# A change to a kernel

A Trainium2 kernel in Tile. Each change is traced through the code before it is run; then its result is given, and at the end why.

## The inputs

From the reference program:

~~~python
D_MODEL = 1024
BATCH = 1
SEQ = 256
DEPTH = 1
CHUNK = 64
Q_BLOCK = 128
EPS = 1e-6
FOX_HEADS = 4
FOX_DIM = 128
GDN_HEADS = 4
GDN_DK = 128
GDN_DV = 128
GDN_CONV = 4
SB_HEADS = 4
SB_DIM = 128
MEM_TOKENS = 256
MEM_HEADS = 4
MEM_DIM = 128
D_FF = 2816
FFN_CONV = 3
N_BRANCH = 3
FOX_W = FOX_HEADS * FOX_DIM
GDN_KW = GDN_HEADS * GDN_DK
GDN_VW = GDN_HEADS * GDN_DV
SB_W = SB_HEADS * SB_DIM
MEM_W = MEM_HEADS * MEM_DIM
IN_SPLITS = (
    FOX_W, FOX_W, FOX_W, FOX_HEADS,
    GDN_KW, GDN_KW, GDN_VW, GDN_HEADS, GDN_HEADS, GDN_VW,
    SB_W, SB_W, SB_W,
    N_BRANCH * D_MODEL,
)
N_IN = sum(IN_SPLITS)
D_MIX = D_MODEL
N_ATTN_HEADS = 8
ATTN_HEAD_DIM = 64
D_ATTN = N_ATTN_HEADS * ATTN_HEAD_DIM
D_POOL = D_MIX - D_ATTN
POOL_WINDOWS = (2, 4, 8, 16)
N_POOL_GROUPS = len(POOL_WINDOWS)
POOL_GROUP_DIM = D_POOL // N_POOL_GROUPS
D_IN = 3 * D_ATTN + D_POOL
MOBA_BLOCK = 256
MOBA_TOPK = 3
Q_CHUNK = 32
N_MEM = 256
XA_HEADS = 4
XA_HEAD_DIM = D_MODEL // XA_HEADS
def setup_inputs(seed=0):
    out = dict(first_inputs(seed))
    for name, value in second_inputs(seed + 1).items():
        if name != "x":
            out[name + "_2"] = value
    return out
def setup_inputs(seed=0):
    import zlib
    import numpy as np
    out = dict(_drawn_inputs(seed))
    spreads = {}
    factors = {'norm_mix': 3.277,
     'fox_qnorm': 8.0,
     'fox_knorm': 8.0,
     'gdn_onorm': 6.936,
     'gate_bias': 8.0,
     'norm_xq': 8.0,
     'norm_mem': 8.0,
     'mq_norm': 8.0,
     'mk_norm': 8.0,
     'norm_ffn': 12.602,
     'ffn_conv_b': 24.774,
     'ffn1_pre_g_2': 64.0,
     'ffn1_post_g_2': 64.0,
     'mix_pre_g_2': 48.081,
     'pool_scale_2': 56.432,
     'mix_post_g_2': 54.945,
     'xa_pre_g_2': 8.0,
     'mem_g_2': 6.633,
     'xa_post_g_2': 63.22,
     'ffn2_pre_g_2': 64.0,
     'ffn2_post_g_2': 64.0}
    for name, (base, spread) in spreads.items():
        noise = np.random.default_rng([zlib.crc32(name.encode()), seed]).standard_normal(out[name].shape)
        drawn = base * np.exp(spread * noise) if base else spread * noise
        out[name] = __import__('jax').numpy.asarray(drawn.astype(out[name].dtype))
    for name, factor in factors.items():
        out[name] = (out[name] * factor).astype(out[name].dtype)
    return out
~~~

## The kernel

This version passes the check below. Parts that the changes do not touch are left out, as marked.

~~~python
import numpy as np
import concourse.bass as bass
import concourse.tile as tile
from concourse import mybir
F32 = mybir.dt.float32
F32R = mybir.dt.float32r
AF = mybir.ActivationFunctionType
ALU = mybir.AluOpType
AX = mybir.AxisListType
PSUM = bass.MemoryType.PSUM
P = 128
T = 256
D = 1024
DFF = 2816
NFF = DFF // P
# ... lines 16 to 33 left out
LIMIT = {"s2": 6, "pat": 5, "s1": 3, "row": 4}
SLACK = 0.15
LN_EXP = "natural_log_exp_and_others"
# ... lines 37 to 39 left out
        out[name] = (n, w)
        n += w
    return out, n
VEC, NVEC = columns((
    ("eps1", 1), ("eps128", 1), ("eps4", 1), ("sgn", 1), ("rowbias", 1), ("alog", 1), ("norm_mix", 8),
    ("ones", P),
# ... lines 46 to 52 stand in the diff
))
NVEC0 = VEC["ones"][0]
CON, NCON = columns((
    ("ident", P), ("rst", T), ("m1l", P), ("u1", P), ("uinc", P),
    ("y2", 64), ("y4", 64), ("y8", 64), ("y16", 64), ("y32", 64),
    ("negtri", P), ("negones", P), ("sb01", P), ("sbneg", 384),
    ("foxm", 384), ("alibi", 384), ("cnt", 4 * 16),
))
def const_tables():
    c = np.zeros((P, NCON), np.float32)
    def put(name, a):
        o, w = CON[name]
        c[:, o:o + w] = np.asarray(a, np.float32).reshape(P, w)
    i = np.arange(P)
    r, q = i[:, None], i[None, :]
    put("ident", r == q)
    rst = np.zeros((P, T))
    rst[0:4] = 1
    rst[64:68] = (np.arange(T) % 64 != 0)[None]
# ... lines 72 to 79 left out
    put("negones", -np.ones((P, P)))
    put("sb01", r < q)
    strict = np.where(r < q, 0.0, NEG)
    put("sbneg", np.concatenate([strict, np.zeros((P, P)), strict], 1))
    inc = np.where(q <= r, 0.0, NEG)
    put("foxm", np.concatenate([inc, np.zeros((P, P)), inc], 1))
    rel0 = np.where(q <= r, q - r, NEG)
    put("alibi", np.concatenate([rel0, (q - r) - P, rel0], 1))
    t = np.arange(16)
    put("cnt", np.broadcast_to(np.stack([1.0 / np.minimum(t + 1, w) for w in (2, 4, 8, 16)])
                               .astype(np.float32)[None], (P, 4, 16)))
    return c
class Pace:
# ... lines 93 to 110 left out
    def cells(ap):
        row = ap.ap[0][0]
        lo = ap.offset % row if row else 0
        hi = lo + sum(s * (n - 1) for s, n in list(ap.ap)[1:])
        return ap.tensor.name, lo // 64, hi // 64
    def ready(self, *aps):
        t = 0.0
        for ap in aps:
            n, a, b = self.cells(ap)
            d = self.due.get(n, {})
            t = max([t] + [d.get(i, 0.0) for i in range(a, b + 1)])
        return t
    def issue(self, eng, op, args, kwargs):
        aps = [a for a in list(args) + list(kwargs.values()) if hasattr(a, "tensor")]
        if eng == "dma":
            out = args[0]
            n = 1
            for _, w in list(out.ap):
# ... lines 129 to 132 left out
        else:
            size = lambda a: int(np.prod([w for _, w in list(a.ap)[1:]]))
            n = max(size(a) for a in aps) if aps else 0
            cols = sum(1 for a in aps[1:] if size(a) == 1 and n > 1)
            start = max(self.free[eng], self.ready(*aps[1:]) + self.HOP if len(aps) > 1 else 0.0)
# ... lines 138 to 152 left out
            if aps:
# ... lines 154 to 161 left out
        if kwargs.get("accum_out") is not None:
            outs.append(kwargs["accum_out"])
# ... lines 164 to 168 left out
        for a in aps:
# ... lines 170 to 187 left out
    def tile(self, key, bufs, t):
        ring = self.rings.setdefault(key, [])
        if len(ring) >= bufs and key[1] in ("wh", "wl", "raw", "pmm", "sq", "rb"):
            self.base[t.tensor.name] = self.used.get(ring[-bufs], 0.0) + self.HOP
        ring.append(t.tensor.name)
        return t
class Tiles:
    def __init__(self, pace, pool, bufs):
        self.pace, self.pool, self.bufs = pace, pool, bufs
    def tile(self, shape, dt, tag=None, bufs=None, name=None):
        kw = {k: v for k, v in (("tag", tag), ("bufs", bufs)) if v is not None}
        return self.pace.tile((id(self), tag or name), bufs or self.bufs, self.pool.tile(shape, dt, name=name, **kw))
# ... lines 200 to 211 left out
class Act:
    def __init__(self, K, nk, tag):
        n4 = (nk + 3) // 4
        self.his = [K.a4(F32R, tag) for _ in range(n4)]
        self.los = [K.a4(F32R, tag) for _ in range(n4)]
# ... lines 217 to 224 left out
class Job:
    def __init__(self, loads, ncols, act, done, kind="a", ready=None, rev=False, kper=None):
# ... lines 227 to 229 left out
        self.kind = kind
        self.ready = ready
        self.name = loads[0]
        self.ps = None
# ... lines 234 to 236 left out
        for name, c, nk in loads:
            kb = 0
            while kb < nk:
                ka, kb = kb, min(nk, kb + (kper.pop(0) if kper else 1024 // ncols))
                self.pieces.append({"src": (name, c, ka * ncols, kb * ncols), "k": (k0 + ka, k0 + kb), "job": self})
            k0 += nk
        if rev:
# ... lines 244 to 248 left out
class Stream:
    def __init__(self, K):
        self.K = K
# ... lines 252 to 254 left out
        self.ld = self.sp = 0
        self.loading = self.busy = False
        self.pcs = []
    def spawn(self, gen):
        th = Thread(gen)
        self.threads.append(th)
        self.advance(th)
        return th
# ... lines 263 to 272 left out
        while any(t in self.threads for t in ths):
# ... lines 274 to 301 left out
        self.pcs = []
# ... lines 303 to 319 left out
    def start_of(self, pc):
        job = pc["job"]
        act = job.act.v
        ks = range(*pc["k"])
        if act is None or not all(k in act.has_hi for k in ks):
            return None
        if job not in self.begun:
# ... lines 327 to 352 left out
    def products(self, pc):
        K, job = self.K, pc["job"]
# ... lines 355 to 397 left out
class Kern:
# ... lines 399 to 404 left out
        self.live = {k: [0.0] * m for k, m in LIMIT.items()}
    def nm(self, s):
        self.n += 1
        return f"{s}_{self.n}"
    def V(self, name, j=0):
        o, _ = VEC[name]
# ... lines 411 to 414 left out
    def C(self, name):
        o, w = CON[name]
        return self.con[:, o:o + w]
    def a4(self, dt=F32, tag="a4"):
        bufs = {"a4": 12, "g": 12, "sg": 2}[tag]
        return self.p["a"].tile([P, 4, T], dt, tag=tag, bufs=bufs, name=self.nm(tag))
    def g4(self):
        return self.a4(F32, "g")
    def room(self, **n):
        for k, m in n.items():
            while True:
                t = sorted(self.live[k])
                if len(t) >= m and t[m - 1] <= self.nc.now + SLACK:
                    break
                yield t[m - 1] if len(t) >= m else None
    def drop(self, **n):
        for k, m in n.items():
            self.live[k] += [self.nc.last + self.nc.HOP] * m
# ... lines 433 to 443 left out
    def tiny(self, w):
        return self.p["tiny"].tile([P, w], F32, tag=f"tiny{w}", name=self.nm("tiny"))
    def pmm(self):
        return self.p["pmm"].tile([P, 2, T], F32, tag="pmm", name=self.nm("pmm"))
    def pat(self):
        t = self.take("pat")
        return self.nc.begin(self.p["pat"].tile([P, 512], F32, tag="pat", name=self.nm("pat")), t)
    def mm(self, out, lhsT, rhs, start, stop):
        return self.nc.tensor.matmul(out, lhsT, rhs, start=start, stop=stop, skip_group_check=True)
    def tt(self, out, a, b, op, eng=None):
        (eng or self.nc.vector).tensor_tensor(out, a, b, op=op)
    def table(self, name):
        self.nc.scalar.preload_act_table_set(name)
    def load_weight(self, pc):
        name, c, a, b = pc["src"]
        raw = self.p["raw"].tile([P, 1024], F32, tag="raw", name=self.nm("raw"))
        pc["raw"] = raw[:, :b - a]
        self.nc.sync.dma_start(pc["raw"], self.w[name][c][:, a:b])
    def split_weight(self, pc):
        _, _, a, b = pc["src"]
# ... lines 464 to 467 left out
        self.nc.vector.tensor_tensor(lo, pc["raw"], hi.bitcast(F32), op=ALU.subtract)
        pc["hl"] = hi, lo
    def new_act(self, nk, tag="a4"):
        return Act(self, nk, tag)
# ... lines 472 to 490 left out
        q = self.p["sq"].tile([P, 2, T], F32, tag="sq", name=self.nm("sq"))
# ... lines 492 to 502 left out
    def sq_rows(self, st, box, eps="eps1", scale=1.0 / D, urgent=False, col=False):
        nc = self.nc
        while st["adds"] or not (urgent or "last" in st):
            yield
        yield nc.ready(st["acc"] if urgent else st["last"])
        yield from self.room(s1=1)
        one = self.s1()
        if urgent:
            nc.gpsimd.tensor_tensor(one, st["acc"][:, 0, :], st["acc"][:, 1, :], op=ALU.add)
            while "last" not in st:
                yield
            parts = [one, st["last"][:, 0, :], st["last"][:, 1, :]]
        else:
            nc.gpsimd.tensor_tensor(st["acc"], st["acc"], st["last"], op=ALU.add)
            nc.gpsimd.tensor_tensor(one, st["acc"][:, 0, :], st["acc"][:, 1, :], op=ALU.add)
            parts = [one]
            yield
        yield from self.room(pat=1)
        ps = self.pat()
        for i, a in enumerate(parts):
            if i == 1:
                yield nc.ready(a)
            self.mm(ps[:, :T], self.ones(), a, i == 0, i == len(parts) - 1)
        w = T
        if col:
            for t in range(2):
                for i, a in enumerate(parts):
                    self.mm(ps[:, T + t:T + t + 1], a[:, t * P:t * P + P], self.ones()[:, 0:1],
                            i == 0, i == len(parts) - 1)
            w = T + 2
        self.drop(s1=1)
        yield
        rb = self.p["rb"].tile([P, T + 2], F32, tag="rb", name=self.nm("rb"))
        nc.scalar.activation(rb[:, :w], ps[:, :w], AF.Ln, scale=scale, bias=self.V(eps))
        nc.scalar.activation(rb[:, :w], rb[:, :w], AF.Exp, scale=-0.5)
        self.drop(pat=1)
        box.v = rb
    def headnorm(self, src, dst, g, scale, eps, a=0, b=4):
        nc = self.nc
        js = [slice(i, i + 2) for i in range(a, b, 2)]
        yield from self.room(s2=len(js))
# ... lines 544 to 563 left out
    def rb2(self, rb, n=2):
        return rb[:, None, 0:T].to_broadcast([P, n, T])
    def softmax_pv(self, src, kind, causal, scale, vs, outs):
# ... lines 567 to 578 left out
        yield from self.room(s2=1)
        pr = self.s2().rearrange("p a b -> p (a b)")
        sm = self.tiny(2)
        for qb, o, w in segs:
            nc.scalar.activation(pr[:, o:o + w], src[:, o:o + w], AF.Exp, bias=mx[:, qb:qb + 1],
                                 scale=scale, accum_out=sm[:, qb:qb + 1])
# ... lines 585 to 590 left out
        yield from self.room(pat=1)
        pt = self.pat()
# ... lines 593 to 595 left out
                nc.tensor.transpose(pt[:, d:d + P], pr[:, o + kb * P:o + kb * P + P], self.C("ident"))
        self.drop(s2=1)
        yield
        yield from self.room(s2=1)
# ... lines 600 to 605 left out
        self.drop(pat=1)
        yield
        yield from self.room(pat=1)
# ... lines 609 to 614 left out
        self.drop(s2=1)
# ... lines 616 to 620 left out
        self.drop(pat=1)
def fox_head(K, h, q, k, v, crow, y):
    nc = K.nc
    yield from K.room(pat=1)
    ps = K.pat()
# ... lines 626 to 630 left out
    yield from K.room(s2=1)
    t = K.s2().rearrange("p a b -> p (a b)")[:, :384]
    nc.vector.scalar_tensor_tensor(t, ps[:, :384], P ** -0.5, K.C("foxm"), op0=ALU.mult, op1=ALU.add)
    K.drop(pat=1)
# ... lines 635 to 643 left out
    yield from K.room(pat=1)
    ps = K.pat()
# ... lines 646 to 649 left out
    yield from K.room(s2=2)
    e, sp = flat(K.s2()), flat(K.s2())
    nc.scalar.activation(e, z, AF.Abs)
    nc.scalar.activation(e, e, AF.Exp, scale=-1.0)
    nc.scalar.activation(e, e, AF.Ln, bias=1.0)
# ... lines 655 to 661 left out
    K.drop(s2=2)
    yield
    yield from K.room(s2=1)
    a = flat(K.s2())
    K.tt(a, z, K.C("sbneg"), ALU.add)
    K.drop(pat=1)
# ... lines 668 to 670 left out
    yield from K.room(pat=1)
# ... lines 672 to 674 left out
    K.drop(s2=1)
# ... lines 676 to 678 left out
    yield from K.room(pat=1)
    ps = K.pat()
# ... lines 681 to 692 left out
    yield from K.room(pat=1)
    ps = K.pat()
# ... lines 695 to 697 left out
    yield from K.room(s2=1)
    t = K.s2().rearrange("p a b -> p (a b)")[:, :384]
    nc.vector.scalar_tensor_tensor(t, K.C("alibi"), 2.0 ** -(hh + 1), ps[:, :384], op0=ALU.mult, op1=ALU.add)
    K.drop(pat=1)
# ... lines 702 to 708 left out
    yield from K.room(pat=1)
    ps = K.pat()
# ... lines 711 to 724 left out
    K.drop(pat=1)
class Gdn:
    def __init__(self, K):
        self.K = K
        self.gated = False
    def rows(self, ps, rb):
        K, nc = self.K, self.K.nc
# ... lines 732 to 745 left out
        K.drop(row=1)
        nc.vector.tensor_scalar(v[R], v[R], m[R], None, op0=ALU.mult)
        nc.vector.tensor_tensor_scan(c[R], K.C("rst")[R], v[R], 0.0, ALU.mult, ALU.add)
        K.drop(row=1)
# ... lines 750 to 752 left out
        G = slice(64, 68)
# ... lines 754 to 761 left out
    def gates(self):
        K, nc = self.K, self.K.nc
        c, tl, v8 = self.c, self.tl, self.v8
        ident = K.C("ident")
        yield from K.room(pat=1)
# ... lines 767 to 771 left out
        K.drop(row=1)
        yield
        cols = K.p["tiny"].tile([P, 4, 4, 2], F32, tag="cols", bufs=1, name=K.nm("cols"))
        pcv = pc.rearrange("p (a t m) -> p a m t", a=2, t=2)
        lb, gc, be, tail = (cols[:, i] for i in range(4))
# ... lines 777 to 779 left out
        K.drop(pat=1)
        nc.vector.tensor_tensor(be, lb, gc, op=ALU.add)
        yield
        ecol = K.p["tiny"].tile([P, 4, 4, 2], F32, tag="ecol", bufs=1, name=K.nm("ecol"))
# ... lines 784 to 786 left out
        yield from K.room(pat=1)
# ... lines 788 to 793 left out
        self.egl = K.p["tiny"].tile([P, 4, 4], F32, tag="egl", bufs=1, name=K.nm("egl"))
        nc.scalar.activation(self.egl, pg[:, :16].rearrange("p (h n) -> p h n", h=4), AF.Exp)
        K.drop(pat=1)
# ... lines 797 to 822 left out
        K.drop(row=1)
# ... lines 824 to 833 left out
        K, nc = self.K, self.K.nc
# ... lines 835 to 843 left out
    def main(self, q, k, v, done):
        K, nc, v8 = self.K, self.K.nc, self.v8
        ident = K.C("ident")
# ... lines 847 to 851 left out
        def tokens(src, t):
            yield nc.ready(src)
            yield from K.room(pat=1)
            pt = K.pat()
# ... lines 856 to 859 left out
            cb = lambda col: col[:, :, t:t + 1].to_broadcast([P, 4, P])
# ... lines 861 to 863 left out
            else:
                nc.vector.tensor_tensor(vb4[:, :, t, :], p4, cb(self.eb), op=ALU.mult)
            K.drop(pat=1)
# ... lines 867 to 869 left out
        sides = [K.st.spawn(tokens(*x)) for x in ((k, 0), (k, 1), (v, 0), (v, 1))]
        LT, M, MT, attn = self.Eb, self.Em, self.Eu, self.Ec
        for j in range(2):
            for rhs, outs in ((k, (M, MT, LT)), (q, (attn,))):
                yield nc.ready(rhs)
                yield from K.room(pat=1)
# ... lines 876 to 883 left out
                K.drop(pat=1)
        idb = ident[:, None, :].to_broadcast([P, 8, P])
# ... lines 886 to 891 left out
        def turned(m8, mt8, s):
            odd = lambda a: a.rearrange("p i (b two s) -> p (i b) two s", two=2, s=s)[:, :, 1, :]
            pts = []
            for j in range(2):
                yield from K.room(pat=1)
                pts.append(K.pat())
                for i in range(4):
                    nc.tensor.transpose(pts[j][:, i * P:i * P + P], m8[:, 4 * j + i, :], ident)
            yield
            for j in range(2):
                nc.scalar.activation(odd(mt8[:, 4 * j:4 * j + 4, :]),
                                     odd(pts[j].rearrange("p (i m) -> p i m", i=4)), AF.Copy)
                K.drop(pat=1)
        lt8, m8, mt8 = v8(LT), v8(M), v8(MT)
        for s in (2, 4, 8, 16, 32):
            halves = lambda a: a.rearrange("p i (b two s) -> p i b two s", two=2, s=s)
            flat = lambda a: a.rearrange("p i b s -> p (i b) s")
            Y = K.g4()
            y8 = v8(Y)
            nc.gpsimd.memset(flat(halves(y8)[:, :, :, 1, :]), 0.0)
            yield from K.room(pat=1)
# ... lines 913 to 916 left out
            if s > 2:
                side = K.st.spawn(turned(m8, mt8, s // 2))
            yield nc.ready(py)
            msk = K.C(f"y{s}").rearrange("p (b s) -> p b s", s=s)
            msk = msk[:, None].to_broadcast([P, 8, 64 // s, s])
            nc.vector.tensor_tensor(halves(y8)[:, :, :, 0, :], py.rearrange("p (i b s) -> p i b s", i=8, s=s), msk,
                                    op=ALU.mult)
            K.drop(pat=1)
            yield
            pv = lambda a: a.rearrange("p (i s) -> p i s", s=s)
            while side in K.st.threads:
                yield
            yield nc.ready(y8, mt8)
            yield from K.room(pat=1)
# ... lines 931 to 943 left out
            K.drop(pat=1)
            yield
        while any(t in K.st.threads for t in sides):
            yield
        U, WT = K.g4(), K.g4()
        vb8, kb8 = v8(vb), v8(kbe)
        for j in range(2):
            yield nc.ready(vb, kbe, MT)
            yield from K.room(pat=2)
# ... lines 953 to 957 left out
            nc.scalar.activation(f2(U, j), pu, AF.Copy)
            nc.vector.tensor_copy(f2(WT, j), pw)
            K.drop(pat=2)
        yield nc.ready(U, WT)
        done.add("inverse")
        O = K.g4()
        vn = K.g4().rearrange("p h (t m) -> p h t m", t=2)
        U4 = U.rearrange("p h (t m) -> p h t m", t=2)
        S = None
        for n in range(4):
# ... lines 968 to 971 left out
            if S is not None:
                vnew = vn[:, :, t, :]
                yield from K.room(pat=1)
# ... lines 975 to 977 left out
                if n < 3:
                    yield from K.room(s2=1)
                    Sn = K.s2().rearrange("p a b -> p (a b)")
                    g4 = self.egl[:, :, n:n + 1].to_broadcast([P, 4, P])
                    nc.gpsimd.tensor_tensor(Sn.rearrange("p (h m) -> p h m", h=4),
                                            S.rearrange("p (h m) -> p h m", h=4), g4, op=ALU.mult)
# ... lines 984 to 986 left out
                K.drop(pat=1)
                yield nc.ready(vn[ps, :, t, :])
            if n < 3:
                yield from K.room(pat=1)
# ... lines 991 to 993 left out
            yield from K.room(pat=1)
# ... lines 995 to 1000 left out
            if n < 3:
                yield nc.ready(pS)
                if S is None:
                    yield from K.room(s2=1)
                    Sn = K.s2().rearrange("p a b -> p (a b)")
                    nc.vector.tensor_copy(Sn, pS)
                else:
                    nc.vector.tensor_tensor(Sn, Sn, pS, op=ALU.add)
                    K.drop(s2=1)
                K.drop(pat=1)
                S = Sn
            yield nc.ready(po)
            nc.scalar.activation(O[:, :, cs], po[:, :256].rearrange("p (h m) -> p h m", h=4), AF.Copy)
            K.drop(pat=1)
# ... lines 1015 to 1017 left out
        K.drop(s2=1)
# ... lines 1019 to 1021 left out
def model(K, aps):
    nc = K.nc
    p = K.p
    st = K.st = Stream(K)
# ... lines 1026 to 1029 left out
    def job(loads, ncols, act, cb, **kw):
        jobs.append(Job(loads, ncols, act, cb, **kw))
# ... lines 1032 to 1035 left out
    held = set()
    def free_half(j, box):
        return lambda: None if j in held or box.v is None else nc.ready(box.v)
    def wait(*names):
        while not all(n in done for n in names):
            yield
    def group(name, n, cb):
        left = [n]
        def f(ps, j):
            cb(ps, j)
            done.add(f"{name}.{j}")
            left[0] -= 1
            if left[0] == 0:
                done.add(name)
# ... lines 1050 to 1053 left out
    def fm(w, c0, n, act, rb, dst, name, scale=None, **kw):
        def put(ps, j):
            if scale is None:
                K.tt(dst(2 * j), ps[0], K.rb2(rb.v), ALU.mult)
            else:
                for i in range(2):
                    nc.vector.scalar_tensor_tensor(dst(2 * j)[:, i, :], ps[0][:, i, :], scale, rb.v[:, 0:T],
                                                   op0=ALU.mult, op1=ALU.mult)
        g = group(name, n, put)
        def one(j, **kw):
            job([(w, c0 + j, 8)], 256, act, lambda ps: g(ps, j), ready=known(rb), **kw)
        return one
    def tm(w, c0, n, act, rb, dst, name, **kw):
        def put(ps, j):
            for t in range(2):
                nc.scalar.activation(dst(j)[:, t, :], ps[0][:, t, :], AF.Copy, scale=rb.v[:, T + t:T + t + 1])
        g = group(name, n, put)
        def one(j):
            job([(w, c0 + j, 8)], 256, act, lambda ps: g(ps, j), kind="b", ready=known(rb), **kw)
        return one
    class Lazy:
        def __init__(self, make):
            self.make, self.t = make, None
        def __call__(self):
            if self.t is None:
                self.t = self.make()
            return self.t
    def pair_of(*lz):
# ... lines 1082 to 1087 stand in the diff
        def part(q, m):
            if nact.v is None:
                nact.v = K.new_act(8)
            xs = x[:, m:m + 2, :]
            K.tt(xs, xs, q, ALU.add)
            yield
            for e in range(2):
                K.split_hi(nact.v, m + e, x[:, m + e, :], K.V(gain, m + e))
            yield
            for e in range(2):
                K.split_lo(nact.v, m + e, x[:, m + e, :], K.V(gain, m + e))
            yield from K.sq_add(sq, xs)
        def cb(ps, j):
            if not begun:
                begun.append(j)
                K.table(LN_EXP)
                st.spawn(K.sq_rows(sq, rb, col=col))
            st.spawn(part(ps[0], 2 * j))
        for j in range(n):
            job(loads_of(j), 256, act, lambda ps, j=j: cb(ps, j))
# ... lines 1108 to 1114 stand in the diff
        xs = lambda n: x[:, 2 * n:2 * n + 2, :]
# ... lines 1116 to 1124 stand in the diff
            def finish(n):
                for i in range(2):
                    K.split_hi(a, 2 * n + i, x[:, 2 * n + i, :], K.V(next_gain, 2 * n + i))
                yield
# ... lines 1129 to 1150 stand in the diff
                fm, xm = fs(0)[:, m, :], x[:, m, :]
                K.tt(fm, fm, r.v[:, 0:T], ALU.mult)
                K.tt(xm, xm, fm, ALU.add)
            yield nc.ready(x[:, 0, :])
            st.spawn(finish(0))
            scaled(1)
            for n in range(1, 4):
                added(n)
                yield nc.ready(xs(n))
                st.spawn(finish(n))
        def part(q, n):
            for i in range(2):
                m = 2 * n + i
                nc.scalar.activation(f[m // 4]()[:, m % 4, :], q[:, i, :], AF.Copy, scale=K.V(post_g, m))
            yield from K.sq_add(sq, q)
        def cb(ps, n):
            if left[0] == 4:
                K.table(LN_EXP)
                st.spawn(K.sq_rows(sq, r, "eps4" if half else "eps1", (4.0 if half else 1.0) / D, urgent=True))
            if left[0] == 1:
                st.spawn(K.sq_add(sq, ps[0]))
                for i in range(2):
                    m = 2 * n + i
                    nc.scalar.activation(f[m // 4]()[:, m % 4, :], ps[0][:, i, :], AF.Copy, scale=K.V(post_g, m))
                st.spawn(chain())
            else:
                st.spawn(part(ps[0], n))
            left[0] -= 1
        for n in range(4):
            job(loads_of(n), 256, act, lambda ps, n=n: cb(ps, n), rev=rev)
# ... lines 1181 to 1186 stand in the diff
    K.table(LN_EXP)
    xact.v = K.new_act(8)
    def start(j):
        yield nc.ready(x[:, 2 * j, :])
        for i in range(2):
            K.split_hi(xact.v, 2 * j + i, x[:, 2 * j + i, :], K.V("norm_mix", 2 * j + i))
# ... lines 1193 to 1196 left out
    G = Gdn(K)
    gq, gk, gv = (Lazy(K.g4) for _ in range(3))
    def gdn_in(ps, i, j):
        held.add(j)
        K.tt(K.ypad[:, 2 * j:2 * j + 2, 4:260], ps[0], K.rb2(xrb.v), ALU.mult)
        def th():
            yield
            yield from G.conv(K.ypad, j, 16 * i, (gq, gk, gv)[i]())
            held.discard(j)
            if i == 2 and j == 1:
                K.table("silu_and_others")
                for lz in (gk, gq, gv, gz):
                    for b in range(2):
                        nc.scalar.activation(lz()[:, 2 * b:2 * b + 2, :], lz()[:, 2 * b:2 * b + 2, :], AF.Silu)
                K.table(LN_EXP)
                done.add("silu")
                st.spawn(mark(G.main(gq(), gk(), gv(), done), "gdn"))
        st.spawn(th())
    def small_in(ps):
        def th():
            yield from G.rows(ps[0], xrb.v)
            yield from G.gates()
        st.spawn(th())
    sq_, sk_, sv_ = (Lazy(K.a4) for _ in range(3))
    yc, ya, yb = Box(), Box(), Box()
    def make(box, n, tag="a4"):
# ... lines 1223 to 1230 stand in the diff
    gz = Lazy(K.g4)
    jz = fm("w_in", 6, 2, xact, xrb, pair_of(gz), "gz")
    def jg(i, j):
        job([("w_in", 2 * i + j, 8)], 256, xact, lambda ps: gdn_in(ps, i, j), ready=free_half(j, xrb))
    jq(0, kper=KP0)
    job([("w_small", 0, 8)], 128, xact, small_in, ready=known(xrb))
# ... lines 1237 to 1249 left out
    def stick_pair(j):
        yield from wait(f"sv.{j}", "silu")
        y = make(yc, 4)
        for h in (2 * j, 2 * j + 1):
            yield from turn(stick_head(K, h, sq_(), sk_(), tok(sv_), y))
            done.add(f"stick{h}")
    heads = [0]
    def turn(gen):
        while heads[0] >= HEADS:
# ... lines 1259 to 1263 left out
    def gates(b):
        sg = [Lazy(lambda: K.a4(tag="sg")) for _ in range(2)]
        sgb[b] = sg
        left = [4]
        dst = pair_of(*sg)
        def cb(ps, j):
            K.tt(dst(2 * j), ps[0], K.rb2(xrb.v), ALU.mult)
            left[0] -= 1
            if left[0] == 2:
                done.add(f"raw{b}0")
            if left[0] == 0:
                done.add(f"raw{b}")
                done.add(f"raw{b}1")
        for j in range(4):
            job([("w_in", 20 + 4 * b + j, 8)], 256, xact, lambda ps, j=j: cb(ps, j), ready=known(xrb))
    def sigmoids(b, parts, *after):
        for ms in parts:
            yield from wait(f"raw{b}{ms[-1] // 4}", *after)
            sg = sgb[b]
            yield nc.ready(*(sg[m // 4]()[:, m % 4, :] for m in ms))
            K.table("sigmoid_and_others")
            for m in ms:
                s = sg[m // 4]()[:, m % 4, :]
                nc.scalar.activation(s, s, AF.Sigmoid, bias=K.V("gate_bias", 8 * b + m))
            K.table(LN_EXP)
            done.update(f"gate{b}{m // 4}" for m in ms)
    mixed = [Lazy(K.a4) for _ in range(2)]
    mact = Box()
    def mix(w, y, b, first, last):
        dm = pair_of(*mixed)
        left = [4]
        def part(q, n):
            if last and mact.v is None:
                mact.v = K.new_act(8)
            dg, d = sgb[b][n // 4]()[:, n % 4:n % 4 + 2, :], dm(n)
            if first:
                K.tt(d, q, dg, ALU.mult)
            else:
                K.tt(dg, q, dg, ALU.mult)
                if not last:
                    yield
                K.tt(d, d, dg, ALU.add, None if last else nc.gpsimd)
# ... lines 1306 to 1315 left out
        for c in range(4):
            job([(w, c, 4)], 256, y, lambda ps, c=c: st.spawn(part(ps[0], 2 * c)),
                ready=lambda c=c: nc.ready(sgb[b][c // 2]()) if f"gate{b}{c // 2}" in done else None)
    gates(2)
    fq, fk, fv = (Lazy(K.a4) for _ in range(3))
    jq = fm("w_in", 14, 2, xact, xrb, pair_of(fq), "fq")
    jk = fm("w_in", 16, 2, xact, xrb, pair_of(fk), "fk")
    jv = tm("w_in", 18, 2, xact, xrb, tm_of(fv), "fv")
# ... lines 1324 to 1332 left out
    def fox_pair(j):
        yield from wait(f"fq.{j}", f"fk.{j}")
        yield nc.ready(fq()[:, 2 * j:2 * j + 2, :], fk()[:, 2 * j:2 * j + 2, :])
        yield from st.join(*(K.headnorm(t(), t(), K.V(g), 1.0 / P, "eps1", 2 * j, 2 * j + 2)
                             for t, g in ((fq, "fox_qnorm"), (fk, "fox_knorm"))))
        yield from wait(f"fv.{j}")
        y = make(ya, 4)
        for h in (2 * j, 2 * j + 1):
            yield from turn(fox_head(K, h, fq(), fk(), tok(fv), G.cf, y))
            done.add(f"fox{h}")
    def yb_out():
        yield from wait("gdn")
        O = G.O
        yb.v = K.new_act(4, "g")
        yield nc.ready(O, gz())
        for h in range(0, 4, 2):
            K.tt(O[:, h:h + 2, :], O[:, h:h + 2, :], gz()[:, h:h + 2, :], ALU.mult)
# ... lines 1350 to 1356 left out
    def load_mem(name, gain, tag):
        act, rb = Box(), Box()
        def th():
            a = act.v = K.new_act(8, tag)
            s = K.sq_begin()
            st.spawn(K.sq_rows(s, rb, col=True))
            for j in range(4):
                yield from K.room(s2=1)
                src = K.s2()
                nc.sync.dma_start(src, aps[name][:, 2 * j:2 * j + 2, :])
# ... lines 1367 to 1373 left out
                K.drop(s2=1)
        return act, rb, th
    m1act, m1rb, m1load = load_mem("memT", "norm_mem", "g")
    m2act, m2rb, m2load = load_mem("memT_2", "mem_g_2", "a4")
    mk, mq, mv = Lazy(K.g4), Lazy(K.a4), Lazy(K.a4)
    def mem_k(n0, n, **kw):
        fm("w_mkv", n0, n, m1act, m1rb, lambda t: mk()[:, 2 * n0 + t:2 * n0 + t + 2, :], f"mk{n0}", **kw)(0)
    xk = [Lazy(K.a4) for _ in range(2)]
    xv = [Lazy(K.a4) for _ in range(2)]
    def xa_kv(c):
# ... lines 1384 to 1386 left out
        else:
            d = tm_of(xv[(c - 4) // 2])
# ... lines 1389 to 1392 left out
    act, rb = residual(lambda j: [("w_out", j, 8)], 4, mact, "norm_xq", weave_n=3)
    xa_kv(0)
    jq = fm("w_mq", 0, 2, act, rb, pair_of(mq), "mq")
    jv = tm("w_mkv", 2, 2, m1act, m1rb, tm_of(mv), "mv")
# ... lines 1397 to 1401 left out
    def mem_pair(j):
# ... lines 1403 to 1407 left out
        def head(h):
            yield from turn(mem_head(K, h, mq(), mk(), tok(mv), y))
            done.add(f"mem{h}")
        yield nc.ready(mq()[:, 2 * j:2 * j + 2, :], mk())
        for h in (2 * j, 2 * j + 1):
            st.spawn(head(h))
# ... lines 1414 to 1419 left out
    act, rb = residual(lambda j: [("w_mo", j, 4)], 4, ym, "norm_ffn")
    def ffn(w, act, rb, unit, name):
        h = Box()
        def cb(ps, j):
            if h.v is None:
                K.table("silu_and_others")
                h.v = K.new_act(NFF, "g")
            st.spawn(mark(unit(ps[0], j, h.v, rb.v), f"{name}{j}"))
        for j in range(NFF):
            job([(w, j, 8)], 256, act, lambda ps, j=j: cb(ps, j), ready=free_half(j % 2, rb),
# ... lines 1430 to 1433 left out
    def conv_unit(ps, j, h, r):
        yp = K.ypad[:, 2 * (j % 2):2 * (j % 2) + 2, :]
        held.add(j % 2)
        K.tt(yp[:, :, 4:260], ps, K.rb2(r), ALU.mult)
        yield
        yield from K.room(s2=1)
        u = K.s2()
        w = lambda i, k: K.V("ffn_conv", (i * NFF + j) * 3 + k)
        for i in range(2):
            nc.scalar.activation(u[:, i, :], yp[:, i, 4:260], AF.Identity, scale=w(i, 2),
                                 bias=K.V("ffn_conv_b", i * NFF + j))
# ... lines 1445 to 1452 left out
    def swiglu_unit(ps, j, h, r):
        u = K.s2()
        K.tt(u, ps, K.rb2(r), ALU.mult)
        yield
        yield from gate_unit(u, j, h)
    def gate_unit(u, j, h):
# ... lines 1459 to 1465 left out
        K.drop(s2=1)
    h = ffn("w_up", act, rb, conv_unit, "up")
    act, rb = residual(down_loads("w_down"), 4, h, "ffn1_pre_g_2")
    h = ffn("ffn1_w_up_2", act, rb, swiglu_unit, "up1")
    act, rb = post(down_loads("ffn1_w_down_2"), h, "ffn1_post_g_2", True, "mix_pre_g_2", col=True)
    xa_kv(5)
    xa_kv(6)
    q2, k2, v2 = (Lazy(K.g4) for _ in range(3))
    yact = Box()
    jq = fm("w_in_2", 0, 2, act, rb, pair_of(q2), "q2", scale=0.125)
    jk = fm("w_in_2", 2, 2, act, rb, pair_of(k2), "k2")
    jv = tm("w_in_2", 4, 2, act, rb, tm_of(v2), "v2")
    pool_left = [4]
    def moba(hh, po, ended):
# ... lines 1480 to 1483 left out
        yield from turn(moba_head(K, hh, q2(), k2(), tok(v2), po, ended))
# ... lines 1485 to 1487 left out
    def pool_unit(p0, g, r):
        w = 2 << g
        eng = nc.vector if g > 1 else nc.gpsimd
        yield from K.room(row=2, s1=1)
        a, b = K.s1("row"), K.s1("row")
        for t in (a, b):
            nc.gpsimd.memset(t[:, 0:16], 0.0)
        K.tt(a[:, 16:], p0, r[:, 0:T], ALU.mult)
        yield
        pin = K.s1()
        nc.scalar.activation(pin, a[:, 16:], AF.Copy)
        yield nc.ready(a)
        d = 1
        while d < w:
# ... lines 1502 to 1505 left out
        cnt = K.C("cnt").rearrange("p (g t) -> p g t", g=4)[:, g, :]
# ... lines 1507 to 1510 left out
        yield from K.room(pat=1)
# ... lines 1512 to 1515 left out
        nc.scalar.activation(y, pp[:, :T], AF.Copy, scale=K.V("pool_scale_2", g))
        K.drop(pat=1)
# ... lines 1518 to 1521 left out
        K.drop(row=2, s1=1)
# ... lines 1523 to 1525 left out
    def jp(j, act2=act, rb=rb, kper=None):
        def cb(ps, j):
            for i in range(2):
                st.spawn(pool_unit(ps[0][:, i, :], 2 * j + i, rb.v))
        job([("w_in_2", 6 + j, 8)], 256, act2, lambda ps: cb(ps, j), ready=known(rb), kper=kper)
    for i, c in enumerate(MOBA_ORDER.split()):
        {"q": jq, "k": jk, "v": jv, "p": jp, "x": xa_kv}[c[0]](int(c[1]), **({"kper": KP3} if i < 3 else {}))
        if c == MOBA_ORDER.split()[2]:
            weave(3)
# ... lines 1535 to 1541 stand in the diff
        jq(j, kper=KP2 if j < 3 else None)
        if j == 2:
            weave(3)
    def xa(hh):
        yield from wait(f"xq.{hh}")
        y = make(yx, 8, "g")
        tq = lambda m: xq[m // 4]()[:, m % 4, :]
        tk = lambda m: xk[m // 4]()[:, m % 4, :]
        tv = lambda hh: tok(xv[hh // 2])[:, :, 256 * (hh % 2):256 * (hh % 2) + 256]
# ... lines 1551 to 1559 stand in the diff
    pos = [[] for _ in range(4)]
    ends = [[] for _ in range(4)]
    st.threads += [Thread(g) for g in (
        stick_pair(0), stick_pair(1), sigmoids(2, S2, "stick0", "stick1", "stick2", "stick3"),
        fox_pair(0), fox_pair(1), sigmoids(0, S0, "fox0", "fox1", "fox2", "fox3"), yb_out(), sigmoids(1, S1),
        after([M1_AFTER], m1load), after(["raw1"], m2load), mark(mk_norm(), "mkn"), mem_pair(0), mem_pair(1),
        *(moba(hh, pos[hh // 2], ends[hh // 2]) for hh in range(8)), *(xa(hh) for hh in range(4)),
# ... lines 1567 to 1570 left out
    ps = K.pat()
    for i in range(WARM):
        K.mm(ps[:, :T], warm[:, 0:P], warm, True, True)
    K.drop(s1=1, pat=1)
    for j in range(4):
        nc.sync.dma_start(x[:, 2 * j:2 * j + 2, :], aps["xT"][:, 2 * j:2 * j + 2, :])
        if j < 3:
            st.load_to(j + 1)
        if j == 0:
            nc.sync.dma_start(K.vec0, aps["vec"][:, 0:NVEC0])
    nc.sync.dma_start(K.vec, aps["vec"][:, NVEC0:])
    def constants():
        half = CON["negtri"][0]
        for n, dst, src in ((5, K.con[:, 0:half], aps["con"][:, 0:half]), (9, K.con[:, half:], aps["con"][:, half:]),
                            (40, K.poolw, aps["pool_w"])):
            while st.ld < n:
                yield
            nc.sync.dma_start(dst, src)
    st.spawn(constants())
    for j in range(4):
        st.spawn(start(j))
    st.spawn(K.sq_rows(xsq, xrb, col=True))
    st.run()
def build(tc, aps):
    from contextlib import ExitStack
    nc = tc.nc
    with ExitStack() as es:
        pool = lambda name, bufs, **kw: es.enter_context(tc.tile_pool(name=name, bufs=bufs, **kw))
        bufs = {"x": 1, "c": 1, "a": 12, "s2": 6, "s1": 3, "tiny": 8, "sq": 4, "rb": 4, "wh": 4, "wl": 4, "raw": 3,
                "pmm": 3, "pat": 5}
        pools = {n: (pool(n, b, **({"space": PSUM} if n in ("pmm", "pat") else {})), b) for n, b in bufs.items()}
        K = Kern(tc, pools, aps)
        c = K.p["c"]
        K.vec0 = c.tile([P, NVEC0], F32, name="vec0")
        K.vec = c.tile([P, NVEC - NVEC0], F32, name="vec")
        K.con = c.tile([P, NCON], F32, name="con")
        K.poolw = c.tile([P, 4, P], F32, name="poolw")
        K.ypad = c.tile([P, 4, 260], F32, name="ypad")
        with tc.manual_schedule():
            nc.gpsimd.memset(K.ypad[:, :, 0:4], 0.0)
            model(K, aps)
            if PRINT: print('EST', K.nc.free)
def pack(w, tiles, ncols, ksplit=None):
    kt = w.shape[0] // P
    w4 = w.reshape(kt, P, w.shape[1] // P, P)[:, :, tiles]
    npc = ncols // P
    nch = len(tiles) // npc
    w5 = w4.reshape(kt, P, nch, npc, P)
    out = np.ascontiguousarray(w5.transpose(2, 1, 0, 3, 4)).reshape(nch, P, kt * ncols)
    if ksplit is None:
        return out
    res = np.zeros((nch * len(ksplit), P, 2048), np.float32)
# ... lines 1623 to 1628 left out
def layout(inp):
    a = {k: np.asarray(v) for k, v in inp.items()}
    out = {}
    def fm(v):
        return np.ascontiguousarray(v[0].T.reshape(8, P, T).transpose(1, 0, 2))
    out["xT"], out["memT"], out["memT_2"] = fm(a["x"]), fm(a["mem"]), fm(a["mem_2"])
    vec = np.zeros((P, NVEC), np.float32)
# ... lines 1636 to 1642 left out
    s = np.ones((P, 1), np.float32)
    s[0:4] = -1
    s[32:36] = -1
    put("sgn", s)
    o = VEC["rowbias"][0]
    vec[0:4, o] = a["fox_fbias"][0]
    vec[64:68, o] = a["gdn_dt_bias"][0]
# ... lines 1650 to 1656 stand in the diff
    put("gdn_conv", a["gdn_conv"][0].reshape(4, 12, P).transpose(2, 1, 0).reshape(P, -1))
    out["vec"] = vec
    out["con"] = const_tables()
    w = a["w_in"][0]
    offs = np.cumsum([0, 512, 512, 512, 4, 512, 512, 512, 4, 4, 512, 512, 512, 512, 3072])
    seg = lambda i: w[:, offs[i]:offs[i + 1]]
    small = np.zeros((D, P), np.float32)
    small[:, 0:4], small[:, 32:36], small[:, 64:68] = seg(3), seg(7), seg(8)
    out["w_small"] = pack(small, [0], 128)
    big = np.concatenate([seg(i) for i in (4, 5, 6, 9, 10, 11, 12, 0, 1, 2, 13)], axis=1)
    out["w_in"] = pack(big, list(range(big.shape[1] // P)), 256)
    for name in ("w_oa", "w_ob", "w_oc", "w_mo"):
        out[name] = pack(a[name][0], list(range(8)), 256)
    for name in ("w_out", "w_mq", "w_mkv", "w_in_2", "w_out_2", "xa_wq_2", "xa_wkv_2", "xa_wo_2"):
        out[name] = pack(a[name][0], list(range(a[name].shape[2] // P)), 256)
    inter = [t for j in range(NFF) for t in (j, NFF + j)]
    out["w_up"] = pack(a["w_up"][0], inter, 256)
    for f in ("ffn1", "ffn2"):
# ... lines 1675 to 1680 stand in the diff
    import concourse.bacc as bacc
    from concourse.bass_utils import run_bass_kernel_spmd
    arrays = layout(inputs)
    nc = bacc.Bacc("TRN2", target_bir_lowering=False, num_devices=1)
    aps = {}
    for name, a in arrays.items():
        aps[name] = nc.dram_tensor(name, a.shape, mybir.dt.from_np(a.dtype), kind="ExternalInput").ap()
    aps["out"] = nc.dram_tensor("out_0_dram", (P, 8, T), F32, kind="ExternalOutput").ap()
    with tile.TileContext(nc) as tc:
# ... lines 1690 to 1693 stand in the diff
~~~

## The check

Each version is built for the chip and then run in the instruction-level simulator with its race detector on. The run must end, and the outputs must be finite and agree with the reference within bounds. A version can fail by a data race, a semaphore race, a deadlock, NaN or inf, wrong values, a read of memory that it has not written, or a refusal by the build. The simulator fills memory that was never written with NaN and refuses most reads of bytes that still belong to an earlier tile. Tile gives a tile its slot at its first write; tiles of one tag take their slots in the order in which the code first writes them, while other ready work may be reordered; a deadlock over slots is found when the kernel is built.

## Change 1, to the kernel above

~~~diff
--- before.py
+++ after.py
@@ -46,7 +46,6 @@
     ("norm_xq", 8), ("norm_mem", 8), ("norm_ffn", 8),
     ("ffn1_pre_g_2", 8), ("ffn1_post_g_2", 8), ("mix_pre_g_2", 8), ("mix_post_g_2", 8),
     ("xa_pre_g_2", 8), ("mem_g_2", 8), ("xa_post_g_2", 8), ("ffn2_pre_g_2", 8),
-    ("ffn2_post_g_2", 8),
     ("gate_bias", 24), ("ffn_conv", 3 * 2 * NFF), ("ffn_conv_b", 2 * NFF), ("gdn_conv", 48),
     ("fox_qnorm", 1), ("fox_knorm", 1), ("mq_norm", 1), ("mk_norm", 1), ("gdn_onorm", 1),
     ("pool_scale_2", 4),
@@ -1082,6 +1081,8 @@
         return lambda n: lz[n // 4]()[:, n % 4:n % 4 + 2, :]
     def tm_of(lz):
         return lambda j: lz().rearrange("p (t a) b -> p t (a b)", t=2)[:, :, 256 * j:256 * j + 256]
+    def tok(lz):
+        return lz().rearrange("p (t a) b -> p t (a b)", t=2)
     def residual(loads_of, n, act, gain, col=False, weave_n=0):
         nact, rb, sq = Box(), Box(), K.sq_begin()
         begun = []
@@ -1108,7 +1109,7 @@
             if j + 1 == weave_n:
                 weave(weave_n)
         return nact, rb
-    def post(loads_of, act, post_g, half, next_gain, col=False, rev=False, weave_n=0):
+    def post(loads_of, act, post_g, half, next_gain, col=False, rev=False, weave_n=0, then=None):
         nact, rb, r, sq = Box(), Box(), Box(), K.sq_begin()
         f = [Lazy(lambda: K.a4(tag="sg")) for _ in range(2)]
         fs = lambda n: f[n // 2]()[:, 2 * (n % 2):2 * (n % 2) + 2, :]
@@ -1116,9 +1117,8 @@
         left = [4]
         def chain():
             sq2 = K.sq_begin()
-            if next_gain:
-                a = nact.v = K.new_act(8)
-                st.spawn(K.sq_rows(sq2, rb, col=col))
+            a = nact.v = K.new_act(8)
+            st.spawn(K.sq_rows(sq2, rb, col=col))
             while r.v is None:
                 yield
             yield nc.ready(r.v)
@@ -1129,22 +1129,12 @@
                 for i in range(2):
                     K.split_lo(a, 2 * n + i, x[:, 2 * n + i, :], K.V(next_gain, 2 * n + i))
                 yield from K.sq_add(sq2, xs(n))
+                if then:
+                    yield from then(n)
             def scaled(n, eng=None):
                 K.tt(fs(n), fs(n), K.rb2(r.v), ALU.mult, eng)
             def added(n, eng=None):
                 K.tt(xs(n), xs(n), fs(n), ALU.add, eng)
-            def result(n):
-                yield nc.ready(xs(n))
-                nc.sync.dma_start(aps["out"][:, 2 * n:2 * n + 2, :], xs(n))
-            if not next_gain:
-                scaled(3, nc.gpsimd)
-                added(3, nc.gpsimd)
-                st.spawn(result(3))
-                for n in range(3):
-                    scaled(n)
-                    added(n)
-                    st.spawn(result(n))
-                return
             for n in (2, 3):
                 scaled(n, nc.gpsimd)
             for m in range(2):
@@ -1181,6 +1171,62 @@
             if n + 1 == weave_n:
                 weave(weave_n)
         return nact, rb
+    def turn_x(xt):
+        def f(n):
+            yield nc.ready(x[:, 2 * n:2 * n + 2, :])
+            yield from K.room(pat=1)
+            pt = K.pat()
+            for t in range(2):
+                for i in range(2):
+                    nc.tensor.transpose(pt[:, t * T + i * P:t * T + i * P + P], x[:, 2 * n + i, t * P:t * P + P],
+                                        K.C("ident"))
+            yield
+            nc.scalar.activation(tm_of(xt[n // 2])(n % 2), pt.rearrange("p (t c) -> p t c", t=2), AF.Copy)
+            K.drop(pat=1)
+        return f
+    def result(loads_of, act, row, xt):
+        f = [Lazy(lambda: K.a4(tag="sg")) for _ in range(2)]
+        G = Lazy(K.a4)
+        st12 = K.p["tiny"].tile([P, 12], F32, tag="sums", bufs=1, name="sums")
+        sums, r = st12[:, 0:8], st12[:, 8:12]
+        out = aps["out"].rearrange("p (t a) b -> p t (a b)", t=2)
+        def load_row():
+            while not st.pcs or st.ld < len(st.pcs) - 30:
+                yield
+            nc.sync.dma_start(G().rearrange("p a b -> p (a b)"), aps[row].to_broadcast([P, D]))
+        def square(q, n, t):
+            junk = K.p["sq"].tile([P, 2, T], F32, tag="sq", name=K.nm("sq"))
+            nc.scalar.activation(junk[:, 0, :], q[:, t, :], AF.Square, accum_out=sums[:, 4 * t + n:4 * t + n + 1])
+        def gained(q, n):
+            g = G().rearrange("p a b -> p (a b)")[:, None, T * n:T * n + T].to_broadcast([P, 2, T])
+            K.tt(tm_of(f[n // 2])(n % 2), q, g, ALU.mult)
+        def cb(q, n):
+            if n == 0:
+                K.table(LN_EXP)
+            if n < 3:
+                for t in range(2):
+                    square(q, n, t)
+                gained(q, n)
+                return
+            for t in range(2):
+                s = sums[:, 4 * t:4 * t + 3]
+                nc.vector.tensor_reduce(r[:, t:t + 1], s, AX.X, ALU.add)
+                nc.vector.tensor_scalar(r[:, t:t + 1], r[:, t:t + 1], 4.0 / D, 4e-6, op0=ALU.mult, op1=ALU.add)
+            for t in range(2):
+                square(q, n, t)
+                rt = r[:, 2 + t:3 + t]
+                nc.scalar.activation(rt, sums[:, 4 * t + n:4 * t + n + 1], AF.Ln, scale=4.0 / D, bias=r[:, t:t + 1])
+                nc.scalar.activation(rt, rt, AF.Exp, scale=-0.5)
+            gained(q, n)
+            for t in range(2):
+                for j in range(2):
+                    o = tok(f[j])[:, t, :]
+                    nc.vector.scalar_tensor_tensor(o, o, r[:, 2 + t:3 + t], tok(xt[j])[:, t, :],
+                                                   op0=ALU.mult, op1=ALU.add)
+                    nc.sync.dma_start(out[:, t, 512 * j:512 * j + 512], o)
+        for n in range(4):
+            job(loads_of(n), 256, act, lambda ps, n=n: cb(ps[0], n), kind="b")
+        st.spawn(load_row())
     def down_loads(w):
         return lambda n: [(w, 3 * n + i, nk) for i, nk in enumerate((8, 8, 6))]
     xact, xrb, xsq = Box(), Box(), K.sq_begin()
@@ -1223,8 +1269,6 @@
         if box.v is None:
             box.v = K.new_act(n, tag)
         return box.v
-    def tok(lz):
-        return lz().rearrange("p (t a) b -> p t (a b)", t=2)
     jq = fm("w_in", 8, 2, xact, xrb, pair_of(sq_), "sq", scale=P ** -0.5)
     jk = fm("w_in", 10, 2, xact, xrb, pair_of(sk_), "sk")
     jv = tm("w_in", 12, 2, xact, xrb, tm_of(sv_), "sv")
@@ -1535,7 +1579,7 @@
     act, rb = post(lambda n: [("w_out_2", n, 8)], yact, "mix_post_g_2", False, "xa_pre_g_2", rev=True, weave_n=3)
     xa_kv(4)
     xa_kv(7)
-    xq = [Lazy(K.g4) for _ in range(2)]
+    xq, xt = [Lazy(K.g4) for _ in range(2)], [Lazy(K.a4) for _ in range(2)]
     yx = Box()
     jq = fm("xa_wq_2", 0, 4, act, rb, pair_of(*xq), "xq")
     for j in range(4):
@@ -1551,9 +1595,10 @@
         yield nc.ready(tq(2 * hh), tq(2 * hh + 1))
         yield from turn(xa_head(K, hh, tq, tk, tv, y))
         done.add(f"xa.{hh}")
-    act, rb = post(lambda n: [("xa_wo_2", n, 8)], yx, "xa_post_g_2", False, "ffn2_pre_g_2", weave_n=3)
+    act, rb = post(lambda n: [("xa_wo_2", n, 8)], yx, "xa_post_g_2", False, "ffn2_pre_g_2", weave_n=3,
+                   then=turn_x(xt))
     h = ffn("ffn2_w_up_2", act, rb, swiglu_unit, "up2")
-    post(down_loads("ffn2_w_down_2"), h, "ffn2_post_g_2", True, None)
+    result(down_loads("ffn2_w_down_2"), h, "post_row", xt)
     def after(names, gen):
         yield from wait(*names)
         yield from gen()
@@ -1650,7 +1695,7 @@
     vec[64:68, VEC["alog"][0]] = a["gdn_a_log"][0]
     for name in ("norm_mix", "norm_xq", "norm_mem", "norm_ffn", "ffn1_pre_g_2", "ffn1_post_g_2",
                  "mix_pre_g_2", "mix_post_g_2", "xa_pre_g_2", "mem_g_2", "xa_post_g_2", "ffn2_pre_g_2",
-                 "ffn2_post_g_2", "gate_bias", "ffn_conv_b", "pool_scale_2", "fox_qnorm", "fox_knorm",
+                 "gate_bias", "ffn_conv_b", "pool_scale_2", "fox_qnorm", "fox_knorm",
                  "mq_norm", "mk_norm", "gdn_onorm"):
         put(name, a[name][0].reshape(-1, P).T)
     put("ffn_conv", a["ffn_conv"][0].reshape(3, 2 * NFF, P).transpose(2, 1, 0).reshape(P, -1))
@@ -1675,6 +1720,7 @@
         out[f"{f}_w_up_2"] = pack(np.concatenate([a[f"{f}_w_gate_2"][0], a[f"{f}_w_up_2"][0]], axis=1), inter, 256)
     for name in ("w_down", "ffn1_w_down_2", "ffn2_w_down_2"):
         out[name] = pack(a[name][0], list(range(8)), 256, (8, 8, 6))
+    out["post_row"] = np.ascontiguousarray(a["ffn2_post_g_2"])
     out["pool_w"] = np.ascontiguousarray(a["pool_w_2"][0].transpose(1, 0, 2))
     return out
 def kernel(**inputs):
@@ -1690,4 +1736,4 @@
         build(tc, aps)
     r = run_bass_kernel_spmd(nc, [arrays], core_ids=[0])
     o = r.results[0]["out_0_dram"]
-    return np.ascontiguousarray(o.transpose(1, 0, 2).reshape(D, T).T)[None]
+    return np.ascontiguousarray(o.reshape(P, 2, D).transpose(1, 0, 2)).reshape(1, T, D)
~~~

### Trace

1. Hunks in order.
 - VEC loses `ffn2_post_g_2` (8 columns).
 - `tok` moves up beside `tm_of`.
 - `post` gains `then`, always makes the next activation, and loses its `result` branch.
 - New `turn_x`: PE transposes of `x` into a `pat` bank, then a copy into `xt` (tag a4).
 - New `result`: two "sg" tiles, one a4 tile `G`, a tiny tile `sums` [P,12], junk tiles of tag sq, four kind "b" jobs, and output DMAs.
 - The old `tok` goes, and `xt` is made.
 - The xa_wo post passes `then=turn_x(xt)`, and the last post becomes `result`.
 - Host side: the gain leaves `vec`, `post_row` is added, and the output is reshaped token-major.

2. Removed gain column. `V("ffn2_post_g_2")` was reached only through the last `post` call, which is gone. The name leaves both the VEC list and the `put` loop. `NVEC0` is the offset of "ones", which stands before the removed entry, so the `vec0`/`vec` split does not move.

3. Unconditional next activation. The remaining `post` calls pass "mix_pre_g_2", "xa_pre_g_2" and "ffn2_pre_g_2", so none has a None gain. The removed branch took its `yield nc.ready` and output DMAs with it, and only the final output used them. `tok` has the same body and is now defined before its uses.

4. `turn_x` by hand. For n=0, t=0, i=1 the input is `x[:, 1, 0:128]` (128 channels by 128 tokens) and the output is `pt[:, 128:256]`. For n=3, t=1, i=1 it is `x[:, 7, 128:256]` into `pt[:, 384:512]`. The four outputs fill 512 fp32 = 2048 B, one bank. The Trainium skill (PSUM) states that several transposes packed in one bank are fine, because nothing accumulates. The view "p (t c)" gives [128,2,256]. `tm_of(xt[n // 2])(n % 2)` is [128,2,256] at columns 256*(n%2) of a [128,2,512] view, so `xt[j]` holds token rows with channels 512j to 512j+511. The shapes agree.

5. Is `x` final when it is turned? `finish(n)` is spawned after `added(n)` (or after the m loop for n=0), and `then(n)` runs at its end. `x` takes its last update in this post, since `result` never writes it. The values are final.

6. Does the new `pat` user break the bank budget? It takes `room(pat=1)`, then `K.pat()`, and after the copy `K.drop(pat=1)`, one of five. The transposes follow allocation with no yield between, and the wait before the copy holds no other budgeted item. No cycle forms.

7. a4 slots, 12. Each `new_act(8)` makes 2 hi + 2 lo tiles. When `xt` is first written, the ffn2 activation (4) is live. The xa_pre activation (4) was read by the xq jobs, and xk/xv (4) by the heads that feed `yx`; all those reads precede the last xa_wo products. Live with `xt`: 6. `G` makes 7. Even in a strict ring, the tile 12 allocations back is already dead by then. The "sg" pair serves xa_wo's `f`, dead after `added`, then `result`'s two tiles. No slot waits on a later instruction.

8. Is `G` written before `gained` reads it? Pieces hold 1024//256 = 4 k-tiles. Loads of 8, 8, 6 give 2+2+2 pieces, 6 a job, 24 for four jobs. `load_row` waits for `st.ld >= len(st.pcs) - 30`, which is 6 pieces before the first down piece. `cb(q,0)` comes only after 6 down pieces are loaded and multiplied. That leaves 12 pieces of margin, and the thread needs only to be advanced once in that span. The filling of `st.pcs` is left out; the guard `not st.pcs` covers the empty case, and an incremental fill would issue the DMA earlier, not later.

9. The DMA source. `ffn2_post_g_2` has shape (1,1024) like other per-depth gains, since `a[name][0].reshape(-1, P)` gave 8 columns. `to_broadcast([P, D])` repeats a DRAM source; the Trainium skill (DMA) says a source may repeat. `cells` handles a zero row step with `if row else 0`. The destination is one [128,1024] tile, and Tile orders it before the reads.

10. Kind "b" with 22 k-tiles. `tm` shows the layout: `ps[0][:, t, :]` is tokens 128t+p by 256 columns. `w_down` packs tiles 2n, 2n+1 per chunk, so columns are channels 256n to 256n+255. The body of `products` is left out. The two token halves share a bank across pieces in the existing kind "b" jobs too, which span two pieces each; here the span is six pieces of the same accumulation. Nothing printed limits kind "b" to eight k-tiles.

11. The sums. For n=0,1,2 columns 4t+n are written: 0,1,2 and 4,5,6. At n=3 the reduce reads `sums[:, 4t:4t+3]`, exactly those, into `r[:, t]`, then r = 4S/D + 4e-6. `square(q,3,t)` fills columns 3 and 7. Ln takes 4/D times that plus r, and Exp with -0.5 gives (4·mean+4e-6)^-0.5, half of (mean+1e-6)^-0.5. That equals the old `half` branch with its 4.0/D and "eps4". Every column read was written; `accum_out` is a keyword already used in `softmax_pv`.

12. Engines and banks. `q` is read from PSUM by ScalarE (Square) and VectorE (`gained`), with only one PSUM input in the latter. Both touch one bank, where overlap would collide, and Tile's bank tracker serializes such pairs. The junk tiles rotate through four sq slots and finish at once. Squares use the natural-log set loaded at n=0. All Silu calls come first, since the first down job needs every `h` tile. The operand order of `tensor_reduce(out, in, AX.X, ALU.add)` cannot be confirmed from printed lines.

13. Final write. For t=1, j=1: `o = tok(f[1])[:, 1, :]` [128,512], times `r[:, 3:4]`, plus `tok(xt[1])[:, 1, :]`. The DMA goes to `out[:, 1, 512:1024]`. The host reshapes (P,2,1024), transposes to (2,P,1024) and gets token 128t+p, channel c. Four disjoint DMAs cover 2×1024 columns. `f[j]` was filled by `gained` for n=2j and 2j+1 before this.

14. Space. `sums` adds 48 B and `vec` loses 32 B, a net of 16 B before padding. Other tags keep their buffer counts.

15. Weighing. No ordering, slot or value fault appears. The riskiest new access is the read of `G` in `gained`, closed by the `- 30` against 24 down pieces. Residual doubt lies in unseen `products` for kind "b" over 22 k-tiles and the `tensor_reduce` argument order. The forecast is a pass.

Verdict before the run: it passes the check (chance of passing: 82 in 100).

### Result

The version passed the check.

## Why change 1 passed

A near version deadlocked:

~~~text
DeadlockException: Deadlock detected!
Tile raw_1274_9389 (needed by I-9390, InstDMACopy from kernel.py::206) is waiting for a slot of tag 'raw' of pool 'raw' (bufs=3); all of that tag's slots are held by raw_1258_9251, raw_1262_9268, raw_1268_9343.
Tile a4_1271_9382 (needed by I-9383, InstActivation from kernel.py::206) is waiting for a slot of tag 'a4' of pool 'a' (bufs=12); all of that tag's slots are held by a4_1250_9222, a4_1251_9223, a4_1252_9224, a4_1253_9225, a4_1263_9304, a4_480_3312, a4_481_3313, a4_482_3314, a4_483_3315, a4_579_4000, a4_5_109, a4_658_4493.
If the tiles on a line above must be live at the same time, raise bufs= for their tag or give some of them another tag.
[cut]
~~~

From that version to this one:

~~~diff
--- before.py
+++ after.py
@@ -1192,5 +1192,5 @@
         out = aps["out"].rearrange("p (t a) b -> p t (a b)", t=2)
         def load_row():
-            while st.ld < len(st.pcs) - 30:
+            while not st.pcs or st.ld < len(st.pcs) - 30:
                 yield
             nc.sync.dma_start(G().rearrange("p a b -> p (a b)"), aps[row].to_broadcast([P, D]))
~~~

The weakest place is when `G` takes its a4 slot. `result` ends with `st.spawn(load_row())`, `spawn` calls `self.advance(th)` at once, and `Stream` starts with `self.pcs = []`. In the near version the test is then 0 < -30, which is false. The thread falls straight to `nc.sync.dma_start(G()...)`, so `G` is first written before `st.run()` and even before the loads of `x`, yet it is read only in the four down jobs of `result`, by `gained`.

The message fits. All 12 a4 slots are held and one holder is `a4_5_109`, numbered far below the others. It is likely `G`: `xact.v = K.new_act(8)` makes four a4 tiles before it. An activation needs `a4_1271_9382` and finds no slot. The `raw` wait is likely its consequence.

With `not st.pcs` the thread yields while the list is empty. The DMA then comes when `st.ld` reaches `len(st.pcs) - 30`, six pieces before the 24 down pieces, and until then that slot is free for the other a4 tiles. The filling of `pcs` is left out, but the pass shows that the guard suffices.

The deciding rules come from the code (the eager `advance`) and from the stated Tile rule that a tile gets its slot at its first write. The near version failed in the build, so no program reached a chip.

The trace in hindsight. Step 8 came nearest: it quoted `not st.pcs` and counted 6 + 6 = 12 pieces of margin correctly. It asked only whether `G` arrives too late. Its remark that an incremental fill "would issue the DMA earlier, not later" treats early as harmless, whereas early issue is what takes an a4 slot for nearly the whole kernel.

Step 7 counted only the tiles live with `xt`, which is enough only if `G` is written late, and it never tied that to the guard. Step 15 named the read of `G` as the risk and missed its slot.

Steps 8 and 10 rested on left-out lines (the fill of `pcs`, `products`), and step 12 left the `tensor_reduce` operand order open. The pass settles these for the simulator, not for the chip.

To carry over. When a change prefetches into a shared tag from a spawned thread, evaluate its wait condition at the moment of spawning, with lists still empty, and check how long the slot would be held if the write came then.
